# A change to a kernel

A Trainium2 kernel in raw Bass. Each change is traced through the code before it is run; then its result is given, and at the end why.

## The inputs

From the reference program:

~~~python
D_MODEL = 1024
BATCH = 1
SEQ = 256
DEPTH = 2
CHUNK = 64
Q_BLOCK = 128
HEAD_DIM = 64
EPS = 1e-6
NEG_INF = -1e30
A_HEADS = 8
A_KV_HEADS = 2
A_GROUP = A_HEADS // A_KV_HEADS
A_WINDOW = 128
A_WIN_CHUNKS = A_WINDOW // CHUNK
B_HEADS = 8
IDX_HEADS = 8
IDX_DIM = 32
TOPK_MAX = 256
C_HEADS = 8
C_Q_LORA = 384
C_KV_LORA = 256
C_NOPE = 64
C_ROPE = 32
C_V = 64
ROPE_BASE = 10000.0
NUM_BUCKETS = 32
MAX_DISTANCE = 128
N_BRANCH = 3
BRANCH_W = A_HEADS * HEAD_DIM
XA_HEADS = 4
XA_HEAD_DIM = D_MODEL // XA_HEADS
N_MEM = 256
D_FF = 3584
N_EXPERTS = 8
TOP_K_EXPERTS = 2
IN_SPLITS = (A_HEADS * HEAD_DIM, A_KV_HEADS * HEAD_DIM, A_KV_HEADS * HEAD_DIM,
             B_HEADS * HEAD_DIM, HEAD_DIM, HEAD_DIM,
             IDX_HEADS * IDX_DIM, IDX_DIM, IDX_HEADS,
             C_Q_LORA, C_KV_LORA, C_ROPE,
             N_BRANCH * D_MODEL)
IN_COLS = sum(IN_SPLITS)
kernel_name = "chunk_causal_hybrid_gated_mixers_moe"
~~~

The reference program's inputs, by name, type and shape:

~~~text
x: float32 [1, 256, 1024]
mem: float32 [1, 256, 1024]
rel_bias: float32 [32, 16]
norm_mix: float32 [2, 1024]
w_in: float32 [2, 1024, 5448]
sinks: float32 [2, 8]
mla_q_norm: float32 [2, 384]
mla_kv_norm: float32 [2, 256]
mla_w_uq: float32 [2, 384, 768]
mla_w_ukv: float32 [2, 256, 1024]
w_branch: float32 [2, 3, 512, 1024]
w_out: float32 [2, 1024, 1024]
norm_xa: float32 [2, 1024]
norm_mem: float32 [2, 1024]
xa_wq: float32 [2, 1024, 1024]
xa_wkv: float32 [2, 1024, 2048]
xa_wo: float32 [2, 1024, 1024]
norm_ffn: float32 [2, 1024]
ffn_w_gu: float32 [1, 1024, 7168]
ffn_w_down: float32 [1, 3584, 1024]
moe_w_router: float32 [1, 1024, 8]
moe_b_router: float32 [1, 8]
moe_w_gu: float32 [1, 8, 1024, 7168]
moe_w_down: float32 [1, 8, 3584, 1024]
final_norm: float32 [1024]
~~~

## The kernel

This version passes the check below. Parts that the changes do not touch are left out, as marked.

~~~python
from contextlib import ExitStack, contextmanager
import numpy as np
import concourse.bass as bass
from concourse import mybir
F32 = mybir.dt.float32
F32R = mybir.dt.float32r
I32 = mybir.dt.int32
ALU = mybir.AluOpType
ACT = mybir.ActivationFunctionType
AX = mybir.AxisListType
P = 128
S = 256
NT = S // P
D = 1024
KD = D // P
DEPTH = 2
# ... lines 17 to 20 left out
A_H, A_KV = 8, 2
# ... lines 22 to 26 left out
F = 3584
E = 8
BUCKETS = 32
# ... lines 30 to 35 left out
RAW = 2048
PIECE_SLOTS = 4
PIECE = 1024
UNITS = F // 512 * 6
PIECES = 2 * UNITS
C_IDENT, C_IOTA, C_TRI, C_ONES = 0, 128, 256, 384
C_COS, C_SIN, C_FLIP, N_CONST = 512, 544, 576, 704
def constants():
# ... lines 44 to 55 left out
    half, exact = BUCKETS // 2, BUCKETS // 4
# ... lines 57 to 61 left out
    onehot = (np.arange(BUCKETS)[:, None] == bucket[None, :]).astype(np.float32)
    return c, onehot
class Tally:
    def __init__(self, nc, ctx, known):
        self.nc, self.ctx, self.known = nc, ctx, known
        self.total, self.steps, self.per_trip = {}, {}, {}
# ... lines 68 to 72 left out
        self.total[s] = 0
        self.names[s] = name
        return s
    def mark(self, sem, *step, by=1):
        self.total[sem] += by
        self.last = (self.names[sem], self.total[sem], self.loop)
        if step:
            self.steps[step] = self.last
        return by
    def same(self, *step):
        self.steps[step] = self.last
# ... lines 84 to 86 left out
    def at(self, *step):
        if self.known is None:
            return 1
        name, value, loop = self.known[0][step]
        if loop is None or loop != self.loop:
            return value
        return self.i * self.known[1][(loop, name)] + value
    @contextmanager
    def perhaps(self):
        after = dict(self.total)
        yield
        self.total = after
# ... lines 99 to 111 left out
        before = dict(self.total)
# ... lines 113 to 117 left out
        for sem in self.total:
# ... lines 119 to 136 left out
        self.unit0, self.piece0 = unit0, piece0
        self.end = piece0 + len(self.pieces)
def plan(w):
    blocks, units, pieces, order = {}, [], [], []
# ... lines 141 to 177 left out
def mixer_stream(gu, down):
    out = []
    J = F // 512
# ... lines 181 to 192 left out
def trunk(nc, a, out, consts, onehot, known):
    with ExitStack() as ctx:
        tally = Tally(nc, ctx, known)
        mark, same, now, at, previous, final = tally.mark, tally.same, tally.now, tally.at, tally.previous, tally.final
        blocks, units, pieces, order, segments = plan(a)
# ... lines 198 to 207 left out
        hT_hi = place("hT_hi", [P, KD, S], F32R)
        hT_lo = place("hT_lo", [P, KD, S], F32R)
# ... lines 210 to 217 left out
        cst = place("cst", [P, N_CONST])
        lora_gain = place("lora_gain", [P, C_QL + C_KVL])
        stats = place("stats", [P, 96])
        sstats = place("sstats", [P, 5, NT, 4, 8])
        sinks = place("sinks", [P, DEPTH, 2, A_H])
# ... lines 223 to 252 left out
        merged = place("merged", [P, NT, D], offset=region + 56 * K1 + 512)
        gate = place("gate", [P, NT, D], offset=region + 64 * K1 + 512)
        gain = [place(f"gain{i}", [P, D], offset=region + 64 * K1 + 512 + 4 * K1 * i) for i in range(2)]
# ... lines 256 to 260 left out
        onehot_sb = place("onehot_sb", [BUCKETS, 384], offset=region)
        table_sb = place("table_sb", [BUCKETS, 16], offset=region + 2 * K1)
# ... lines 263 to 277 left out
        hid = place("hid", [P, 2, 512], offset=region + 15 * K1)
        sil = place("sil", [P, NT, 512], offset=region + 31 * K1)
        hidT_hi = place("hidT_hi", [P, 2, 4, P], F32R, offset=region + 19 * K1)
        hidT_lo = place("hidT_lo", [P, 2, 4, P], F32R, offset=region + 23 * K1)
# ... lines 282 to 292 left out
        sem = tally.semaphore
        raw_loaded = [sem(f"raw{i}_loaded") for i in range(RAW_SLOTS)]
        gain_loaded = [sem(f"gain{i}_loaded") for i in range(2)]
        bank_full = [sem(f"bank{b}_full") for b in range(8)]
        act_freed = [sem(f"bank{b}_freed_by_act") for b in range(8)]
        dve_freed = [sem(f"bank{b}_freed_by_dve") for b in range(8)]
# ... lines 299 to 302 left out
        consts_loaded = sem("consts_loaded")
        exp_ready = sem("exp_ready")
        expert_step = sem("expert_step")
        high_copied = sem("high_copied")
# ... lines 307 to 318 left out
        norm_ready = sem("norm_ready")
        out_stored = sem("out_stored")
        piece_used = sem("piece_used")
# ... lines 322 to 328 left out
        sinks_loaded = sem("sinks_loaded")
        squares_ready = sem("squares_ready")
# ... lines 331 to 338 stand in the diff
        ident = cst[:, C_IDENT:C_IDENT + P]
        def heads(ap, n):
            return ap.rearrange("p (h k) -> p h k", h=n)
        def load_unit(sp, n, src, size, l_base=None, m=None):
            slot = n % RAW_SLOTS
            if n >= RAW_SLOTS:
                if m is None:
                    sp.wait_ge(low_ready, last_piece[n - RAW_SLOTS] + 1)
                else:
                    sp.wait_ge(low_ready, now(low_ready, l_base + 2 * (m - RAW_SLOTS) + 2))
            sp.dma_start(raw[:, slot, 0:size].rearrange("p (k n) -> p k n", k=src.shape[1]), src).then_inc(
                raw_loaded[slot], mark(raw_loaded[slot], "raw", n, by=16))
# ... lines 351 to 357 left out
        class Splitter:
            def __init__(self, eng, high):
                self.eng, self.high, self.next = eng, high, 0
            def one(self, p, unit, off, size):
                slot, ps = unit % RAW_SLOTS, p % PIECE_SLOTS
                src = raw[:, slot, off:off + size]
# ... lines 364 to 379 left out
            def dense(self, p, n):
                for q in range(p, p + n):
                    self.one(q, U0 + (q - P0) // 2, PIECE * ((q - P0) % 2), PIECE)
            def through(self, l, name, b, ahead=0):
                self.to(min(blocks[(l, name, b)].end + ahead, self.limit(l)))
            def upto(self, l, name, b, k):
                self.to(min(blocks[(l, name, b)].piece0 + k + 2, self.limit(l)))
# ... lines 387 to 457 left out
        J = F // 512
        def fill(pe, b, reader):
            if tally.total[b, "act"]:
                pe.wait_ge(act_freed[b], now(act_freed[b], tally.total[b, "act"]))
            if tally.total[b, "dve"]:
                pe.wait_ge(dve_freed[b], now(dve_freed[b], tally.total[b, "dve"]))
            tally.total[b, reader] += 1
        MIXERS = {
            "experts": (1, segments[1][0], segments[1][1], E, 0),
            "experts2": (1, segments[1][0] + UNITS * E, segments[1][1] + PIECES * E, E, 1),
        }
        U0, P0 = segments[0][:2]
        HALF_SQ = 84
# ... lines 471 to 477 stand in the diff
                    fill(pe, t, "dve")
# ... lines 479 to 495 stand in the diff
                pe.wait_ge(low_ready, at("low", p))
                for hi, lo, c, b, st, en in jobs:
# ... lines 498 to 535 stand in the diff
                    sp_.one(q, U0 + (q - P0) // 2, PIECE * ((q - P0) % 2), PIECE)
            def silu(g, free):
                act.wait_ge(piece_used, at(g, "G"))
                act.wait_ge(rstd_ready, at(0, "ffn", "rstd"))
                for t in range(NT):
                    if free:
                        act.wait_ge(dve_freed[2 + t], free[t])
                    act.activation(sil[:, t], bank[t][:, :], ACT.Silu, scale=rstd(0, "ffn", t)).then_inc(act_freed[t], mark(act_freed[t], g, "silu", t))
            def high_hidden(g):
                for t in range(NT):
                    act.wait_ge(bank_full[t], at(g, "hid", t))
# ... lines 547 to 551 left out
            with tally.trips(act, "dense", J - 1):
# ... lines 553 to 560 left out
        def dense_dve(dve, sp_):
# ... lines 562 to 568 left out
                    dve.scalar_tensor_tensor(hid[:, t], bank[2 + t][:, :], rstd(0, "ffn", t), sil[:, t], ALU.mult, ALU.mult).then_inc(
                        dve_freed[2 + t], mark(dve_freed[2 + t], g, "act", t))
            def low_hidden(g):
                for t in range(NT):
                    dve.wait_ge(high_copied, at("hi", g, "hid", t))
                    dve.tensor_tensor(hidT_lo[:, t], heads(bank[t][:, :], 4), hidT_hi[:, t].bitcast(F32),
                                      ALU.subtract).then_inc(dve_freed[t], mark(dve_freed[t], "lo", g, "hid", t))
            pieces(P0 + 2, 6)
            times_up("dense first")
            with tally.trips(dve, "dense", J - 1):
                pieces(P0 + 8, 8)
                low_hidden("dense")
                pieces(P0 + 16, 2)
                times_up("dense")
                pieces(P0 + 18, 2)
# ... lines 584 to 599 stand in the diff
                pe.wait_ge(norm_ready, at(1, "ffn", "normed", 1))
            for half in range(2):
                b = 7 - half
                fill(pe, b, "dve")
                for i in range(4):
                    for t in range(NT):
                        ins = pe.matmul(bank[b][:, i * P:(i + 1) * P], h[:, t, (4 * half + i) * P:(4 * half + i + 1) * P],
                                        pick[:, t], start=t == 0, stop=t == NT - 1)
                ins.then_inc(bank_full[b], mark(bank_full[b], g, "gather", which, half))
# ... lines 609 to 622 left out
        def mixer_pe(pe, g):
# ... lines 624 to 631 left out
            with tally.trips(pe, g, trips):
                q = [0]
                def piece(acts, k_of, outs, first, last):
                    p = p0 + q[0]
                    q[0] += 1
                    pe.wait_ge(high_ready, at("high", p))
                    hi, lo = acts
                    for c in range(PIECE // 512):
                        k = k_of(c)
                        wh = whi[:, p % PIECE_SLOTS, 512 * c:512 * c + 512]
                        o = bank[outs[c]][:, :]
                        pe.matmul(o, hi[:, k], wh, start=first and (c == 0 or outs[0] != outs[1]), stop=False)
                        pe.matmul(o, lo[:, k], wh, start=False, stop=False)
                    pe.wait_ge(low_ready, at("low", p))
                    for c in range(PIECE // 512):
                        wl = wlo[:, p % PIECE_SLOTS, 512 * c:512 * c + 512]
                        en = last and (c == 1 or outs[0] != outs[1])
                        ins = pe.matmul(bank[outs[c]][:, :], hi[:, k_of(c)], wl, start=False, stop=en)
                        if en and c == 0:
                            ins.then_inc(bank_full[4], mark(bank_full[4], g, "out0"))
                    ins.then_inc(piece_used, mark(piece_used, "used", p))
                def columns(name, j, b):
                    fill(pe, b, "act" if name == "G" else "dve")
                    for i in range(4):
                        piece((xg_hi, xg_lo), lambda c: 2 * i + c, (b, b), i == 0, i == 3)
                    same(g, name, j)
                def down(j):
                    pe.wait_ge(dve_freed[HID_BANK[j]], at("lo", g, "hid", j))
                    if j == 0:
                        fill(pe, 4, "act")
                        fill(pe, 5, "dve")
                    for i in range(4):
                        piece((hidT_hi[:, j % 2], hidT_lo[:, j % 2]), lambda c: i, (4, 5), j == 0 and i == 0, j == J - 1 and i == 3)
# ... lines 665 to 738 left out
        def mixer_dve(dve, sp_, g):
# ... lines 740 to 758 left out
            def add_back(which):
                for t in range(NT):
                    for nb in range(2):
                        b = BACK[t][nb]
                        dve.wait_ge(bank_full[b], at(g, "back", which, t, nb))
                        cs = slice(512 * nb, 512 * nb + 512)
# ... lines 765 to 811 left out
        def route(dve):
# ... lines 813 to 815 left out
                dve.scalar_tensor_tensor(rt[:, 0, t], bank[7][:, t * E:(t + 1) * E], rstd(1, "ffn", t), r_bias[:, :],
                                         ALU.mult, ALU.add).then_inc(*((dve_freed[7], mark(dve_freed[7], "logits")) if t else
                                                                       (vector_step, mark(vector_step))))
# ... lines 819 to 875 left out
            for rnd in range(2):
                dve.tensor_scalar(tab[:, rnd, 0:E, 0:2].rearrange("p e t -> p t e"), rt[:, 10], -float(P * rnd), None, ALU.add).then_inc(
# ... lines 878 to 881 left out
                dve.wait_ge(vector_step, tally.total[vector_step])
            dve.tensor_scalar(more[:, :], rs[:, 10:11], P + 0.5, None, ALU.is_gt).then_inc(more_known, mark(more_known, "more"))
# ... lines 884 to 894 stand in the diff
                while units[n] is not None:
                    src, k0, ku, col, width = units[n]
# ... lines 897 to 906 stand in the diff
                for m in range(2):
                    load_unit(sp, n + m, view[:, bass.ds(k + 2 * m, 2), :], RAW, base, None if base is None else m0 + m)
            def expert_trip(g, expert):
                l, u0, p0, trips, rnd = MIXERS[g]
                stream = mixer_stream(a["moe_w_gu"][0], a["moe_w_down"][0])
                for m, (_, _, _, src, row, ku, col, width) in enumerate(stream):
# ... lines 913 to 923 stand in the diff
                expert_trip("experts", i)
            def store_out(g):
                for t in range(NT):
                    sp.wait_ge(y_normed, at(g, "fin", "y", t))
                    sp.dma_start(out.rearrange("b (t p) d -> p (b t) d", p=P)[:, t:t + 1, :], y_out[:, t:t + 1, :]).then_inc(
                        out_stored, mark(out_stored, g, "out_stored", t, by=16))
            sp.wait_ge(more_known, at("more"))
            again = sp.value_load(more[0:1, 0:1], min_val=0, max_val=1)
            store_out("experts")
            with tally.perhaps(), sp.If(again > 0):
                sp.wait_ge(out_stored, at("experts", "out_stored", 1))
# ... lines 935 to 941 left out
        def _(pool):
            pool.dma_start(sinks[:, :, 0, :], a["sinks"].partition_broadcast(P)).then_inc(
                sinks_loaded, mark(sinks_loaded, "sinks", by=16))
            pool.memset(stats[:, 95:96], -0.5).then_inc(pool_step, mark(pool_step, "half"))
            pool.wait_ge(pool_step, at("half"))
            def load_gain(i, key, src):
                pool.dma_start(gain[i][:, :], src.partition_broadcast(P)).then_inc(
                    gain_loaded[i], mark(gain_loaded[i], *key, by=16))
            def power(key, cols):
                pool.wait_ge(mean_ready, at(*key, "ms"))
                c0, n = cols
                pool.tensor_tensor(stats[:, c0 + 2 * n:c0 + 3 * n], stats[:, c0 + n:c0 + 2 * n],
# ... lines 954 to 960 stand in the diff
            pool.memset(biasA[0:64, :, 0:64], NEG).then_inc(pool_step, mark(pool_step, "maskA0"))
# ... lines 962 to 1062 left out
        def _(act):
# ... lines 1064 to 1067 left out
            def half_square(l, q, t):
                cs = slice(512 * q, 512 * q + 512)
                act.activation(merged[:, t, cs], x[:, t, cs], ACT.Square, accum_out=half_sq(l, q, t)).then_inc(
                    squares_ready, mark(squares_ready, l, "ffn", "half", q, t))
            def norm_sums(l, name, src, junk):
                c0, n = cols(l, name)
                if tally.total[squares_ready]:
                    act.wait_ge(squares_ready, tally.total[squares_ready])
                for t in range(NT):
                    square((l, name, "ssq", t), src[:, t, :], junk[:, t, :], c0 + t)
# ... lines 1078 to 1081 left out
            def to_high(l, name, hi, halves=(0, 1)):
                for q in halves:
                    for t in range(NT):
                        transposed_high((l, name, t, q), hi, 4 * q, t, 4 + 2 * t + q)
# ... lines 1086 to 1112 left out
            def weighed_high(l, m, t):
                act.wait_ge(bank_full[PV_BANK[t]], at(l, m, "pv", t))
                if t == 0 and m != "A":
                    act.wait_ge(piece_used, at("lin", l, "YA" if m == "B" else "YB", 1, 1))
                act.activation(oT_hi[:, :, t * P:(t + 1) * P], heads(bank[PV_BANK[t]][:, :], 4), ACT.Copy).then_inc(
                    high_copied, mark(high_copied, l, m, "oT_hi", t))
# ... lines 1119 to 1121 left out
            def relu(l, t):
                for r in range(4):
# ... lines 1124 to 1146 stand in the diff
                evac(l, "PA", 1, 0, lambda b: pa1(b, 0))
                if l == 0:
# ... lines 1149 to 1275 left out
                sp_.upto(l, "XO", 1, 0)
                if tally.total[squares_ready]:
                    act.wait_ge(squares_ready, tally.total[squares_ready])
                for t in range(NT):
                    act.wait_ge(dve_freed[lin_bank(l, "XO", 0, t)], at("merge", l, "XO", 0, t))
                    half_square(l, 0, t)
# ... lines 1282 to 1289 stand in the diff
                to_high(l, "T3", hT_hi, (1,))
                if l:
# ... lines 1292 to 1315 left out
        def _(pe):
            def linear(l, name, b, hi, lo, *turned, first=0, last=None):
                blk = blocks[(l, name, b)]
                w_ = blk.width
                outs = [bank[lin_bank(l, name, b, t)][:, 0:w_] for t in range(NT)]
                if first == 0:
                    for t in range(NT):
                        fill(pe, lin_bank(l, name, b, t),
                             "act" if name[0] == "G" else "dve" if name in BOTH_DVE else ("act", "dve")[t])
                for n_, (u, off, k0, kp) in list(enumerate(blk.pieces))[first:last]:
                    p = blk.piece0 + n_
                    pe.wait_ge(high_ready, at("high", p))
                    for t in range(NT):
                        if turned and k0 % 4 == 0:
                            pe.wait_ge(high_copied, at("hi", l, *turned, t, k0 // 4))
                        for kk in range(kp):
                            pe.matmul(outs[t], hi[:, k0 + kk, t * P:(t + 1) * P], whi[:, p % PIECE_SLOTS, kk * w_:(kk + 1) * w_],
                                      start=k0 + kk == 0, stop=False)
                    for t in range(NT):
                        if turned and k0 % 4 == 0:
                            pe.wait_ge(dve_freed[4 + 2 * t + k0 // 4], at("lo", l, *turned, t, k0 // 4))
                        for kk in range(kp):
                            pe.matmul(outs[t], lo[:, k0 + kk, t * P:(t + 1) * P], whi[:, p % PIECE_SLOTS, kk * w_:(kk + 1) * w_],
                                      start=False, stop=False)
                    pe.wait_ge(low_ready, at("low", p))
                    for kk in range(kp):
                        k = k0 + kk
                        wl = wlo[:, p % PIECE_SLOTS, kk * w_:(kk + 1) * w_]
                        for t in range(NT):
                            ts = slice(t * P, (t + 1) * P)
                            ins = pe.matmul(outs[t], hi[:, k, ts], wl, start=False, stop=k == blk.kt - 1)
                            if k == blk.kt - 1 and t == 0:
                                ins.then_inc(
                                    bank_full[lin_bank(l, name, b, 0)], mark(bank_full[lin_bank(l, name, b, 0)], "lin", l, name, b, 0))
                    ins.then_inc(piece_used, mark(piece_used, "used", p))
                if last in (None, len(blk.pieces)):
                    same("lin", l, name, b, 1)
# ... lines 1353 to 1357 left out
            def turn_all(l, name, src, sem, step, halves=(0, 1)):
                for q in halves:
                    for t in range(NT):
                        pe.wait_ge(sem, at(*step(q, t)))
                        turn([(src[:, t, (4 * q + i) * P:(4 * q + i + 1) * P], P, i * P) for i in range(4)],
                             4 + 2 * t + q, "dve", l, name, t, q)
# ... lines 1364 to 1380 left out
            def weigh(l, m, t, v_of, groups):
# ... lines 1382 to 1392 left out
                ins.then_inc(bank_full[b], mark(bank_full[b], l, m, "pv", t))
# ... lines 1394 to 1400 left out
                    ins.then_inc(bank_full[4 + r], mark(bank_full[4 + r], l, "IB", t, r))
            pe.wait_ge(table_loaded, at("table"))
# ... lines 1403 to 1420 stand in the diff
                for i, (b, _, _) in enumerate(TA(l)):
                    if i < 2:
# ... lines 1423 to 1577 left out
                def weigh_x(t, q):
# ... lines 1579 to 1590 left out
                    ins.then_inc(bank_full[b], mark(bank_full[b], l, "X", "pv", t, q))
                linear(l, "XV", 1, mT_hi, mT_lo, last=2)
                turn_xprobs(0)
                linear(l, "XV", 1, mT_hi, mT_lo, first=2, last=3)
                turn_xprobs(1)
# ... lines 1596 to 1605 stand in the diff
                if l:
                    def router(hi, lo, k, st, en):
                        return pe.matmul(bank[0][0:E, 0:S], hi[:, k], lo[:, k], start=st, stop=en)
                    pe.wait_ge(router_low, at("r_lo"))
                    fill(pe, 0, "act")
                    for q in range(2):
                        if q:
                            turn_all(l, "T3", h, norm_ready, lambda q, t: (l, "ffn", "h", q, t), (1,))
                        for t in range(NT):
                            pe.wait_ge(high_copied, at("hi", l, "T3", t, q))
# ... lines 1616 to 1630 left out
                    tri, ones = cst[:, C_TRI:C_TRI + P], cst[:, C_ONES:C_ONES + P]
# ... lines 1632 to 1634 left out
                    pe.matmul(bank[6][:, 16:24], ones, rt[:, 5, 0], start=True, stop=False)
                    pe.matmul(bank[6][:, 16:24], ones, rt[:, 5, 1], start=False, stop=True).then_inc(
# ... lines 1637 to 1643 stand in the diff
                mixer_pe(pe, "experts2")
            pe.drain()
        @block.vector
        def _(dve):
# ... lines 1648 to 1672 left out
            def times_gain(l, name, q, t):
                cs = slice(512 * q, 512 * q + 512)
                if name == "XO":
                    dve.wait_ge(dve_freed[lin_bank(l, "XO", q, t)], at("merge", l, "XO", q, t))
                dve.tensor_tensor(h[:, t, cs], x[:, t, cs], gain[0][:, cs], ALU.mult).then_inc(
                    norm_ready, mark(norm_ready, l, "ffn" if name == "XO" else name, "h", q, t))
# ... lines 1679 to 1684 left out
            def to_low(l, name, hi, lo, halves=(0, 1)):
                for q in halves:
                    for t in range(NT):
                        transposed_low((l, name, t, q), hi, lo, 4 * q, t, 4 + 2 * t + q)
# ... lines 1689 to 1693 left out
                    ins = dve.tensor_scalar(dst, src, rstd(l, "mix", t), None, ALU.mult) if name in FROM_X else dve.tensor_copy(dst, src)
                    if i == len(ps) - 1:
                        ins.then_inc(dve_freed[bk], mark(dve_freed[bk], "evac", l, name, b, t))
            def scaled_scores(l, m, t, heads_of, buf, bias, scale):
                nk = NK[t]
                j0 = S - nk
                for b, hs in heads_of:
# ... lines 1701 to 1707 left out
                    src = heads(bank[b][:, 0:n * nk], n)
# ... lines 1709 to 1755 left out
            def merge(l, name, b, t, first):
# ... lines 1757 to 1759 left out
                cs = slice(512 * b, 512 * b + 512)
# ... lines 1761 to 1763 left out
                else:
                    dve.tensor_tensor(gate[:, t, cs], bank[bk][:, 0:512], gate[:, t, cs], ALU.mult).then_inc(
                        dve_freed[bk], mark(dve_freed[bk], "gated", l, name, b, t))
                    dve.wait_ge(dve_freed[bk], at("gated", l, name, b, t))
                    dve.tensor_tensor(merged[:, t, cs], merged[:, t, cs], gate[:, t, cs], ALU.add).then_inc(
                        merged_ready, mark(merged_ready, "merge", l, name, b, t))
            def add_to_x(l, name, b, t):
                bk = lin_bank(l, name, b, t)
                dve.wait_ge(summed(l, name, b, t), at("lin", l, name, b, t))
# ... lines 1773 to 1781 stand in the diff
                for n_, hh in enumerate([r + 4 * g for r in range(4) for g in range(2)]):
                    r, g = hh % 4, hh // 4
                    if g == 0:
                        dve.wait_ge(relu_ready, at(l, "relu", t, r))
                    src = bank[4 + r][:, g * nk:(g + 1) * nk]
# ... lines 1787 to 1799 left out
            def topk(l, t, name, b, k):
# ... lines 1801 to 1807 left out
                        sp_.toward(l, name, b, k)
                dve.tensor_scalar(sc, sc, 0.5 * TAKEN, NEG, ALU.is_gt, ALU.mult).then_inc(
# ... lines 1810 to 1822 stand in the diff
                evac(l, "PA", 0, 1, lambda b: [(tokAB[:, 1, 0:512], b[:, 0:512], 1.0)])
                evac(l, "PA", 1, 1, lambda b: pa1(b, 1))
# ... lines 1825 to 1828 left out
                                        heads(bank[4 + j][:, :], 2)).then_inc(dve_freed[4 + j], mark(dve_freed[4 + j], "biasB", j))
                sp_.upto(l, "PB", 0, 1)
# ... lines 1831 to 1836 stand in the diff
                sp_.upto(l, "PB", 1, 2)
                scaled_scores(l, "A", 1, pair_banks(1), smA[1], biasA, HD ** -0.5)
                sp_.upto(l, "PC", 0, 0)
                evac(l, "PB", 1, 1, lambda b: pb1(b, 1))
# ... lines 1841 to 1997 left out
                dve.wait_ge(gain_loaded[0], at(l, "ffn", "gain"))
                for t in range(NT):
                    add_to_x(l, "XO", 0, t)
                for t in range(NT):
                    times_gain(l, "XO", 0, t)
                sp_.through(l, "XO", 1)
# ... lines 2004 to 2011 stand in the diff
                c0, _ = cols(l, "ffn")
                for q in range(2):
                    for t in range(NT):
                        dve.wait_ge(squares_ready, at(l, "ffn", "half", q, t))
                c = HALF_SQ + 4 * l
                dve.tensor_tensor(stats[:, c0:c0 + 2], stats[:, c:c + 2], stats[:, c + 2:c + 4], ALU.add).then_inc(
                    vector_step, mark(vector_step))
                dve.wait_ge(vector_step, tally.total[vector_step])
                dve.tensor_scalar(stats[:, c0 + 2:c0 + 4], stats[:, c0:c0 + 2], 1.0 / D, EPS, ALU.mult, ALU.add).then_inc(
                    mean_ready, mark(mean_ready, l, "ffn", "ms"))
                to_low(l, "T3", hT_hi, hT_lo, (1,))
                if l:
                    dve.wait_ge(rstd_ready, at(l, "ffn", "rstd"))
                    for t in range(NT):
                        dve.tensor_scalar(h[:, t, :], h[:, t, :], rstd(l, "ffn", t), None, ALU.mult).then_inc(
                            norm_ready, mark(norm_ready, l, "ffn", "normed", t))
                if l:
                    route(dve)
# ... lines 2030 to 2039 stand in the diff
                    dve.wait_ge(squares_ready, at(g, "fin", "ssq", t))
                    dve.tensor_scalar(stats[:, c + 2 + t:c + 3 + t], stats[:, c + t:c + t + 1], 1.0 / D, EPS, ALU.mult,
                                      ALU.add).then_inc(mean_ready, mark(mean_ready, g, "fin", "ms", t))
                dve.wait_ge(gain_loaded[0], at("fin", "gain"))
                for t in range(NT):
                    dve.wait_ge(rstd_ready, at(g, "fin", "rstd", t))
                    dve.scalar_tensor_tensor(y_out[:, t, :], x[:, t, :], stats[:, c + 4 + t:c + 5 + t], gain[0][:, :],
                                             ALU.mult, ALU.mult).then_inc(y_normed, mark(y_normed, g, "fin", "y", t))
# ... lines 2048 to 2058 left out
def build(fresh, shapes):
    known = None
    for _ in range(2):
        nc = fresh()
        a = {n: nc.dram_tensor(f"in_{n}", shapes[n], F32, kind="ExternalInput").ap() for n in _INS}
        consts = nc.dram_tensor("in_consts", [P, N_CONST], F32, kind="ExternalInput").ap()
        onehot = nc.dram_tensor("in_onehot", [BUCKETS, 384], F32, kind="ExternalInput").ap()
        out = nc.dram_tensor("out", [1, S, D], F32, kind="ExternalOutput").ap()
        tally = trunk(nc, a, out, consts, onehot, known)
# ... lines 2068 to 2077 left out
~~~

## The check

Each version is built for the chip and then run in the instruction-level simulator with its race detector on. The run must end, and the outputs must be finite and agree with the reference within bounds. A version can fail by a data race, a semaphore race, a deadlock, NaN or inf, wrong values, a read of memory that it has not written, or a refusal by the build. The simulator fills memory that was never written with NaN and refuses most reads of bytes that still belong to an earlier tile.

## Change 1, to the kernel above

~~~diff
--- before.py
+++ after.py
@@ -331,8 +331,9 @@
         table_loaded = sem("table_loaded")
         top_ready = sem("top_ready")
         vector_step = sem("vector_step")
-        x_loaded = sem("x_loaded")
-        x_settled = sem("x_settled")
+        x_loaded = [sem(f"x{q}_loaded") for q in range(2)]
+        ident_loaded = sem("ident_loaded")
+        first_gain_loaded = sem("first_gain_loaded")
         y_normed = sem("y_normed")
         bias_dram = nc.dram_tensor("bias_by_difference", [16, 384], F32, kind="Internal")
         bank = [ctx.enter_context(nc.psum_tensor(f"bank{b}", [P, 512], F32)) for b in range(8)]
@@ -471,7 +472,7 @@
         def half_sq(l, q, t):
             c = HALF_SQ + 4 * l + 2 * q + t
             return stats[:, c:c + 1]
-        def dense_pe(pe, turn_rest):
+        def dense_pe(pe, turn_rest, turn_next):
             def turn_hidden(g, ready):
                 for t in range(NT):
                     pe.wait_ge(dve_freed[2 + t], ready[t])
@@ -479,17 +480,23 @@
                     for i in range(4):
                         ins = pe.transpose(bank[t][:, i * P:(i + 1) * P], hid[:, t, i * P:(i + 1) * P], ident)
                     ins.then_inc(bank_full[t], mark(bank_full[t], g, "hid", t))
-            def piece(p, jobs, half=None):
+            def piece(p, jobs, half=None, hidden=None):
                 pe.wait_ge(high_ready, at("high", p))
                 if half is not None:
                     for t in range(NT):
                         pe.wait_ge(high_copied, at("hi", 0, "T3", t, half))
+                if hidden is not None:
+                    for t in range(NT):
+                        pe.wait_ge(high_copied, at("hi", hidden, "hid", t))
                 for hi, lo, c, b, st, en in jobs:
                     wh = whi[:, p % PIECE_SLOTS, 512 * c:512 * c + 512]
                     pe.matmul(bank[b][:, :], hi, wh, start=st, stop=False)
                 if half is not None:
                     for t in range(NT):
                         pe.wait_ge(dve_freed[4 + 2 * t + half], at("lo", 0, "T3", t, half))
+                if hidden is not None:
+                    for t in range(NT):
+                        pe.wait_ge(dve_freed[t], at("lo", hidden, "hid", t))
                 for hi, lo, c, b, st, en in jobs:
                     wh = whi[:, p % PIECE_SLOTS, 512 * c:512 * c + 512]
                     pe.matmul(bank[b][:, :], lo, wh, start=False, stop=False)
@@ -498,38 +505,51 @@
                     wl = wlo[:, p % PIECE_SLOTS, 512 * c:512 * c + 512]
                     ins = pe.matmul(bank[b][:, :], hi, wl, start=False, stop=en)
                 ins.then_inc(piece_used, mark(piece_used, "used", p))
-            def columns(p, b0, i, first=None):
-                piece(p + i, [(hT_hi[:, 2 * i + c, t * P:(t + 1) * P], hT_lo[:, 2 * i + c, t * P:(t + 1) * P], c, b0 + t,
+            def columns(p, b0, i, half=None):
+                piece(p, [(hT_hi[:, 2 * i + c, t * P:(t + 1) * P], hT_lo[:, 2 * i + c, t * P:(t + 1) * P], c, b0 + t,
                                i == 0 and c == 0, i == 3 and c == 1) for c in range(2) for t in range(NT)],
-                      None if first is None else i // 2)
-            def gate_up(g, p, between=None):
+                      half)
+            def gate_up_first(g, p):
+                for b0, reader in ((0, "act"), (2, "dve")):
+                    for t in range(NT):
+                        fill(pe, b0 + t, reader)
+                for n_, (b0, i) in enumerate(((0, 0), (0, 1), (2, 0), (2, 1), (0, 2), (0, 3), (2, 2), (2, 3))):
+                    if n_ == 2:
+                        turn_rest()
+                    columns(p + n_, b0, i, None if b0 else i // 2)
+                    if i == 3:
+                        same(g, "GU"[b0 // 2])
+            def gate_up(g, p, between):
                 for b0, reader in ((0, "act"), (2, "dve")):
                     for t in range(NT):
                         fill(pe, b0 + t, reader)
                     for i in range(4):
-                        if g == "dense first" and b0 == 0 and i == 2:
-                            turn_rest()
-                        columns(p + 2 * b0, b0, i, 0 if g == "dense first" and b0 == 0 else None)
-                        if b0 and i == 1 and between:
+                        columns(p + 2 * b0 + i, b0, i)
+                        if b0 and i == 1:
                             turn_hidden(g, between)
                     same(g, "GU"[b0 // 2])
-            def down(g, p, last):
-                for t in range(NT):
-                    pe.wait_ge(dve_freed[t], at("lo", g, "hid", t))
+            def down(g, p):
                 for i in range(4):
-                    piece(p + i, [(hidT_hi[:, t, i], hidT_lo[:, t, i], c, 4 + 2 * t + c, False, last and i == 3)
-                                  for c in range(2) for t in range(NT)])
-            gate_up("dense first", P0)
+                    piece(p + i, [(hidT_hi[:, t, i], hidT_lo[:, t, i], c, 4 + 2 * t + c, False, False)
+                                  for c in range(2) for t in range(NT)], None, None if i else g)
+            def down_last(g, p):
+                for c in range(2):
+                    for n_ in range(2):
+                        if c and n_:
+                            turn_next()
+                        piece(p + 2 * c + n_, [(hidT_hi[:, t, 2 * n_ + k], hidT_lo[:, t, 2 * n_ + k], k, 4 + 2 * t + c, False, n_ == 1 and k == 1)
+                                               for k in range(2) for t in range(NT)], None, None if c or n_ else g)
+                    same("dense", "out", c)
+            gate_up_first("dense first", P0)
             pe.wait_ge(expert_step, at("dense", "zero"))
             for b in range(4, 8):
                 fill(pe, b, "dve")
                 pe.matmul(bank[b][:, :], hidT_hi[:, 0, 0], hT_hi[:, 0:2, :], start=True, stop=False)
             with tally.trips(pe, "dense", J - 1):
                 gate_up("dense", P0 + 8, [previous("dense", "act", t) for t in range(NT)])
-                down("dense", P0 + 16, False)
+                down("dense", P0 + 16)
             turn_hidden("dense last", [final("dense", "act", t) for t in range(NT)])
-            down("dense last", P0 + PIECES - 4, True)
-            same("dense", "out")
+            down_last("dense last", P0 + PIECES - 4)
         def dense_act(act, sp_):
             def pieces(p, n):
                 for q in range(p, p + n):
@@ -584,16 +604,15 @@
             pieces(P0 + PIECES - 4, 2)
             low_hidden("dense last")
             pieces(P0 + PIECES - 2, 2)
-            dve.wait_ge(piece_used, at("dense", "out"))
+        def dense_out(dve, c):
+            dve.wait_ge(piece_used, at("dense", "out", c))
+            cs = slice(512 * c, 512 * c + 512)
             for t in range(NT):
-                for c in range(2):
-                    b = 4 + 2 * t + c
-                    cs = slice(512 * c, 512 * c + 512)
-                    dve.tensor_tensor(x[:, t, cs], bank[b][:, :], x[:, t, cs], ALU.add).then_inc(
-                        dve_freed[b], mark(dve_freed[b], "dense", "added", t, c))
+                b = 4 + 2 * t + c
+                dve.tensor_tensor(x[:, t, cs], bank[b][:, :], x[:, t, cs], ALU.add).then_inc(
+                    dve_freed[b], mark(dve_freed[b], "dense", "added", t, c))
             for t in range(NT):
-                for c in range(2):
-                    dve.wait_ge(dve_freed[4 + 2 * t + c], at("dense", "added", t, c))
+                dve.wait_ge(dve_freed[4 + 2 * t + c], at("dense", "added", t, c))
         def gather_pe(pe, g, which):
             pe.wait_ge(expert_step, at(g, "pick", which))
             if which == "first":
@@ -884,11 +903,13 @@
         block = ctx.enter_context(nc.Block())
         @block.sync
         def _(sp):
-            sp.dma_start(onehot_sb[:, :], onehot).then_inc(table_loaded, mark(table_loaded, "onehot", by=16))
-            sp.dma_start(table_sb[:, :], a["rel_bias"]).then_inc(table_loaded, mark(table_loaded, "table", by=16))
-            sp.dma_start(x[:, :, :], a["x"].rearrange("b (t p) d -> p (b t) d", p=P)).then_inc(
-                x_loaded, mark(x_loaded, "x_in", by=16))
-            sp.dma_start(cst[:, :], consts).then_inc(consts_loaded, mark(consts_loaded, "consts", by=16))
+            x_in = a["x"].rearrange("b (t p) d -> p (b t) d", p=P)
+            sp.dma_start(ident, consts[:, C_IDENT:C_IDENT + P]).then_inc(ident_loaded, mark(ident_loaded, "ident", by=16))
+            sp.dma_start(x[:, :, 0:512], x_in[:, :, 0:512]).then_inc(x_loaded[0], mark(x_loaded[0], "x_in", 0, by=16))
+            sp.dma_start(gain[0][:, :], a["norm_mix"][0].partition_broadcast(P)).then_inc(
+                first_gain_loaded, mark(first_gain_loaded, 0, "mix", "gain", by=16))
+            sp.dma_start(x[:, :, 512:1024], x_in[:, :, 512:1024]).then_inc(x_loaded[1], mark(x_loaded[1], "x_in", 1, by=16))
+            sp.wait_ge(x_loaded[0], at("x_in", 0))
             n = 0
             def straight(l):
                 nonlocal n
@@ -897,10 +918,13 @@
                     view = src.rearrange("(k p) n -> p k n", p=P)[:, k0:k0 + ku, col:col + width]
                     load_unit(sp, n, view, ku * width)
                     n += 1
-            def dense_gu(j, n, base=None, m0=0):
+                    if n == 1:
+                        sp.dma_start(cst[:, C_IDENT + P:], consts[:, C_IDENT + P:]).then_inc(
+                            consts_loaded, mark(consts_loaded, "consts", by=16))
+            def dense_gu(j, n, base=None, m0=0, halves=(0, 1, 0, 1), sides=(0, 0, 1, 1)):
                 view = a["ffn_w_gu"].rearrange("e (k p) n -> p (e k) n", p=P)
                 for m in range(4):
-                    src = view[:, 4 * (m % 2):4 * (m % 2) + 4, bass.ds(512 * j + F * (m // 2), 512)]
+                    src = view[:, 4 * halves[m]:4 * halves[m] + 4, bass.ds(512 * j + F * sides[m], 512)]
                     load_unit(sp, n + m, src, RAW, base, None if base is None else m0 + m)
             def dense_down(k, n, base=None, m0=0):
                 view = a["ffn_w_down"].rearrange("e (k p) n -> p (e k) n", p=P)
@@ -913,11 +937,13 @@
                     view = src[bass.ds(expert, 1)].rearrange("e (k p) n -> p (e k) n", p=P)[:, row // P:row // P + ku, col:col + width]
                     load_unit(sp, u0 + m, view, ku * width, p0, m)
             straight(0)
-            dense_gu(0, U0)
+            dense_gu(0, U0, halves=(0, 0, 1, 1), sides=(0, 1, 0, 1))
             with tally.trips(sp, "dense", J - 1) as i:
                 dense_gu(i + 1, U0 + 4, P0 + 8, 0)
                 dense_down(4 * i, U0 + 8, P0 + 8, 4)
-            dense_down(4 * (J - 1), U0 + UNITS - 2)
+            for c in range(2):
+                load_unit(sp, U0 + UNITS - 2 + c, a["ffn_w_down"].rearrange("e (k p) n -> p (e k) n", p=P)
+                          [:, 4 * (J - 1):4 * J, 512 * c:512 * c + 512], RAW)
             n += UNITS
             straight(1)
             with tally.trips(sp, "experts", E) as i:
@@ -954,7 +980,6 @@
                                               stats[:, 95:96].to_broadcast([P, n]), ALU.pow).then_inc(
                                                   rstd_ready, mark(rstd_ready, *key, "rstd"))
                 pool.wait_ge(rstd_ready, at(*key, "rstd"))
-            load_gain(0, (0, "mix", "gain"), a["norm_mix"][0])
             power((0, "mix"), cols(0, "mix"))
             for j in range(4):
                 pool.wait_ge(act_freed[4 + j], at("biasA", j))
@@ -1124,23 +1149,30 @@
                     act.wait_ge(bank_full[4 + r], at(l, "IB", t, r))
                     v = bank[4 + r][:, 0:2 * NK[t]]
                     act.activation(v, v, ACT.Relu, scale=(I_D * I_H) ** -0.5).then_inc(relu_ready, mark(relu_ready, l, "relu", t, r))
+            act.dma_start(onehot_sb[:, :], onehot).then_inc(table_loaded, mark(table_loaded, "onehot", by=16))
+            act.dma_start(table_sb[:, :], a["rel_bias"]).then_inc(table_loaded, mark(table_loaded, "table", by=16))
             act.wait_ge(bank_full[4], at("bias_vec"))
             act.activation(bias_vec[:, :], bank[4][0:16, 0:384], ACT.Copy).then_inc(
                 act_freed[4], mark(act_freed[4], "bias_vec_out"))
             act.wait_ge(act_freed[4], at("bias_vec_out"))
             act.dma_start(bias_dram.ap(), bias_vec[:, :]).then_inc(bias_stored, mark(bias_stored, "bias_stored", by=16))
             for l in range(DEPTH):
-                if l == 0:
-                    act.wait_ge(x_loaded, at("x_in"))
-                else:
-                    act.wait_ge(x_settled, at("x_moved", l - 1, 1))
-                sp_.through(l, "PA", 0)
-                to_high(l, "T1", hT_hi)
-                norm_sums(l, "mix", x, merged)
+                sp_.upto(l, "PA", 0, -1)
+                to_high(l, "T1", hT_hi, (0,))
+                sp_.upto(l, "PA", 0, 0)
+                to_high(l, "T1", hT_hi, (1,))
                 if l == 0:
                     act.wait_ge(bias_stored, at("bias_stored"))
                     act.dma_start(bias_rows[:, :, :], bass.AP(tensor=bias_dram.ap().tensor, offset=0, ap=[[1, P], [384, 16], [1, S]])
                                    ).then_inc(bias_loaded, mark(bias_loaded, "bias_rows", by=16))
+                sp_.through(l, "PA", 0)
+                if l == 0:
+                    act.wait_ge(x_loaded[1], at("x_in", 1))
+                else:
+                    for t in range(NT):
+                        for c in range(2):
+                            act.wait_ge(dve_freed[4 + 2 * t + c], at("dense", "added", t, c))
+                norm_sums(l, "mix", x, merged)
                 sp_.upto(l, "PB", 0, 0)
                 act.wait_ge(rstd_ready, at(l, "mix", "rstd"))
                 evac(l, "PA", 0, 0, lambda b: [(tokAB[:, 0, 0:512], b[:, 0:512], 1.0)])
@@ -1282,8 +1314,9 @@
                 sp_.through(l, "XO", 1)
                 if not l:
                     sp_.dense(P0, 2)
+                act.wait_ge(piece_used, at("used", blocks[(l, "XO", 1)].piece0 + 1))
+                to_high(l, "T3", hT_hi, (0,))
                 act.wait_ge(piece_used, at("lin", l, "XO", 1, 1))
-                to_high(l, "T3", hT_hi, (0,))
                 for t in range(NT):
                     act.wait_ge(dve_freed[lin_bank(l, "XO", 1, t)], at("merge", l, "XO", 1, t))
                     half_square(l, 1, t)
@@ -1403,18 +1436,22 @@
             fill(pe, 4, "act")
             pe.matmul(bank[4][0:16, 0:384], table_sb[:, :], onehot_sb[:, :], start=True,
                       stop=True).then_inc(bank_full[4], mark(bank_full[4], "bias_vec"))
-            pe.wait_ge(consts_loaded, at("consts"))
+            pe.wait_ge(ident_loaded, at("ident"))
             for l in range(DEPTH):
-                turn_all(l, "T1", h, norm_ready, lambda q, t: (l, "mix", "h", q, t))
-                linear(l, "PA", 0, hT_hi, hT_lo, "T1")
+                if l == 0:
+                    turn_all(l, "T1", h, norm_ready, lambda q, t: (l, "mix", "h", q, t), (0,))
+                linear(l, "PA", 0, hT_hi, hT_lo, "T1", last=1)
+                turn_all(l, "T1", h, norm_ready, lambda q, t: (l, "mix", "h", q, t), (1,))
+                linear(l, "PA", 0, hT_hi, hT_lo, "T1", first=1)
                 linear(l, "PA", 1, hT_hi, hT_lo)
+                linear(l, "PB", 0, hT_hi, hT_lo, last=1)
                 if l == 0:
+                    pe.wait_ge(consts_loaded, at("consts"))
                     pe.wait_ge(bias_loaded, at("bias_rows"))
                     for j in range(8):
                         fill(pe, 4 + j % 4, ("act", "dve")[j // 4])
                         pe.matmul(bank[4 + j % 4][:, :], cst[:, C_FLIP:C_FLIP + P], bias_rows[:, 2 * j:2 * j + 2, :], start=True,
                                   stop=True).then_inc(bank_full[4 + j % 4], mark(bank_full[4 + j % 4], "bias", j))
-                linear(l, "PB", 0, hT_hi, hT_lo, last=1)
                 for t in range(NT):
                     pe.wait_ge(freed[t][lin_bank(l, "PA", 0, t)], at("evac", l, "PA", 0, t))
                     pe.wait_ge(freed[t][lin_bank(l, "PA", 1, t)], at("evac", l, "PA", 1, t))
@@ -1596,10 +1633,10 @@
                 weigh_x(0, 0)
                 linear(l, "XV", 1, mT_hi, mT_lo, first=3)
                 weigh_x(1, 0)
-                linear(l, "XO", 0, hT_hi, hT_lo, "X", "pv", last=2)
+                linear(l, "XO", 0, hT_hi, hT_lo, "X", "pv", last=1)
                 weigh_x(0, 1)
                 weigh_x(1, 1)
-                linear(l, "XO", 0, hT_hi, hT_lo, "X", "pv", first=2)
+                linear(l, "XO", 0, hT_hi, hT_lo, "X", "pv", first=1)
                 linear(l, "XO", 1, hT_hi, hT_lo, last=2)
                 turn_all(l, "T3", h, norm_ready, lambda q, t: (l, "ffn", "h", q, t), (0,))
                 linear(l, "XO", 1, hT_hi, hT_lo, first=2)
@@ -1637,7 +1674,8 @@
                         bank_full[6], mark(bank_full[6], "places"))
                     mixer_pe(pe, "experts")
                 else:
-                    dense_pe(pe, lambda: turn_all(0, "T3", h, norm_ready, lambda q, t: (0, "ffn", "h", q, t), (1,)))
+                    dense_pe(pe, lambda: turn_all(0, "T3", h, norm_ready, lambda q, t: (0, "ffn", "h", q, t), (1,)),
+                             lambda: turn_all(1, "T1", h, norm_ready, lambda q, t: (1, "mix", "h", q, t), (0,)))
             pe.wait_ge(more_known, at("more"))
             again = pe.value_load(more[0:1, 0:1], min_val=0, max_val=1)
             with tally.perhaps(), pe.If(again > 0):
@@ -1773,9 +1811,6 @@
                 cs = slice(512 * b, 512 * b + 512)
                 dve.tensor_tensor(x[:, t, cs], bank[bk][:, 0:512], x[:, t, cs], ALU.add).then_inc(
                     dve_freed[bk], mark(dve_freed[bk], "merge", l, name, b, t))
-            dve.wait_ge(sinks_loaded, at("sinks"))
-            dve.tensor_scalar(sinks[:, :, 1, :], sinks[:, :, 0, :], -1.0, None, ALU.mult).then_inc(vector_step, mark(vector_step))
-            dve.wait_ge(vector_step, tally.total[vector_step])
             def index_scores(l, t):
                 nk = NK[t]
                 sc = score[:, t, 0:nk]
@@ -1810,13 +1845,20 @@
                     mask_ready, mark(mask_ready, l, "topk", t))
             for l in range(DEPTH):
                 if l == 0:
-                    dve.wait_ge(x_loaded, at("x_in"))
-                dve.wait_ge(gain_loaded[0], at(l, "mix", "gain"))
-                for q in range(2):
+                    dve.wait_ge(first_gain_loaded, at(l, "mix", "gain"))
+                    for q in range(2):
+                        dve.wait_ge(x_loaded[q], at("x_in", q))
+                        for t in range(NT):
+                            times_gain(l, "mix", q, t)
+                sp_.upto(l, "PA", 0, -1)
+                to_low(l, "T1", hT_hi, hT_lo, (0,))
+                if l:
+                    dense_out(dve, 1)
                     for t in range(NT):
-                        times_gain(l, "mix", q, t)
+                        times_gain(l, "mix", 1, t)
+                sp_.upto(l, "PA", 0, 0)
+                to_low(l, "T1", hT_hi, hT_lo, (1,))
                 sp_.through(l, "PA", 0)
-                to_low(l, "T1", hT_hi, hT_lo)
                 norm_ms(l, "mix")
                 sp_.upto(l, "PB", 0, 0)
                 dve.wait_ge(rstd_ready, at(l, "mix", "rstd"))
@@ -1831,6 +1873,10 @@
                 take_out(l, "TA", TA(l))
                 sp_.upto(l, "PB", 1, 0)
                 evac(l, "PB", 0, 1, lambda b: [(tokAB[:, 1, 0:512], b[:, 0:512], 1.0)])
+                if l == 0:
+                    dve.wait_ge(sinks_loaded, at("sinks"))
+                    dve.tensor_scalar(sinks[:, :, 1, :], sinks[:, :, 0, :], -1.0, None, ALU.mult).then_inc(vector_step, mark(vector_step))
+                    dve.wait_ge(vector_step, tally.total[vector_step])
                 dve.wait_ge(pool_step, at("maskA"))
                 scaled_scores(l, "A", 0, pair_banks(0), smA[0], biasA, HD ** -0.5)
                 masked_max(l, "A", 0, 8, P, smA[0], True)
@@ -2004,8 +2050,8 @@
                 if not l:
                     sp_.dense(P0, 2)
                     dve.memset(hidT_hi[:, 0, 0].bitcast(F32), 0.0).then_inc(expert_step, mark(expert_step, "dense", "zero"))
+                to_low(l, "T3", hT_hi, hT_lo, (0,))
                 add_to_x(l, "XO", 1, 0)
-                to_low(l, "T3", hT_hi, hT_lo, (0,))
                 times_gain(l, "XO", 1, 0)
                 add_to_x(l, "XO", 1, 1)
                 times_gain(l, "XO", 1, 1)
@@ -2030,10 +2076,11 @@
                     mixer_dve(dve, sp_, "experts")
                 else:
                     dense_dve(dve, sp_)
+                    dense_out(dve, 0)
+                    dve.wait_ge(gain_loaded[0], at(1, "mix", "gain"))
+                    for t in range(NT):
+                        times_gain(1, "mix", 0, t)
                 sp_.next = segments[l][1] + PIECES * segments[l][2]
-                if l == 0:
-                    for t in range(NT):
-                        dve.tensor_copy(sstats[:, 4, t, 3, 4:5], x[:, t, 0:1]).then_inc(x_settled, mark(x_settled, "x_moved", l, t))
             def final_norm(g):
                 c = FIN_COLS[g]
                 for t in range(NT):
~~~

### Trace

1. The diff, in its order:
 - Semaphores: `x_loaded` becomes two, `x_settled` goes, `ident_loaded` and `first_gain_loaded` arrive.
 - `dense_pe`: hidden waits move into `piece`. `gate_up_first` interleaves banks 0/1 and 2/3. `down_last` goes column half by column half. `turn_next` is called inside it.
 - `dense_out(dve, c)` adds banks 4,6 (c=0) or 5,7 (c=1) into `x`.
 - `sp`: ident, two halves of `x`, gain, then the other constants after the first unit. First dense units and last two down units are reordered.
 - `pool`: first `load_gain` removed.
 - `act`: table DMAs; T1 in halves; earlier `bias_rows` DMA; new waits before `norm_sums`; T3 half 0 after XO 1's second piece.
 - `pe`: T1 in halves, bias matmuls after PB 0's first piece, XO 0 split at 1.
 - `dve`: sinks negation moved, T1 in halves, `to_low` T3 earlier, early `times_gain(1, "mix", 0, t)`.

2. Start-up loads. Does anything read `x` before both halves land? DVE waits `x_loaded[q]` before each `times_gain` half. ACT waits only `x_loaded[1]`, then squares the whole row. But ACT has already run `to_high(l, "T1", hT_hi, (0,))`, which follows PE transposes of `h`, which follow DVE's wait on `x_loaded[0]`. Both halves are therefore ordered before the squares.

3. Constants. `ident` is columns 0..127, the later DMA writes columns 128..703; they do not overlap. PE waits `ident_loaded` before T1 and `consts_loaded` before reading `C_FLIP`. In `straight`, `n == 1` holds once only, after the first unit. Other readers of cos and sin lie in omitted lines; nothing printed shows one before the bias matmuls.

4. Table and gain. Two ACT DMAs give `table_loaded` 32, and `at("table")` was the second mark, 32; the full total is awaited. ACT issues both before `act.wait_ge(bank_full[4], at("bias_vec"))`, so PE gets its table. The first gain has its own semaphore and DVE waits it. Later `gain_loaded[0]` values are recomputed by the tally because the pool mark is gone.

5. T1 in layer 0. PA 0 has four pieces of two k each. `last=1` reads k 0,1 after T1 half 0 (banks 4,6). Half 1 goes to banks 5,7. `first=1` runs k0=2, 4, 6, and at k0=4 it waits half 1. ACT splits piece 0, copies half 0, splits piece 1, copies half 1, then pieces 2,3; DVE does the same. Four slots are free at the start. No cycle.

6. Bias matmuls later on PE. Can PB 0's first piece wait for something behind the bias copies? ACT and DVE both run `sp_.upto(l, "PB", 0, 0)` before their PA evacuations, and the first piece needs no more than that. The PA evacuations also come before the bias copies on ACT, so a `fill` that needs them is satisfied. `bias_rows` is loaded after `bias_stored`, and PE waits `bias_loaded`.

7. First dense gate/up. Units U0..U0+3 now hold G k0-3, U k0-3, G k4-7, U k4-7. Pieces P0..P0+7 are (0,0),(0,1),(2,0),(2,1),(0,2),(0,3),(2,2),(2,3), which matches exactly. `turn_rest` still precedes P0+2. Half 1 is waited at P0+4, in a G piece, before U uses it. Start is at i=0, c=0, stop at i=3, c=1.

8. `same(g, "G")` now falls on P0+5 instead of P0+3. Could ACT wait in `silu("dense first")` before it has split P0+4 and P0+5? DVE is safe: `pieces(P0 + 2, 6)` precedes `times_up("dense first")`. ACT's order is in omitted lines 547 to 551. Four slots allow it to be that far ahead, but the printed lines do not decide it. This stays a residual risk.

9. Down pieces in the loop. `piece(..., hidden=g)` waits `high_copied` before hi matmuls and `dve_freed[t]` "lo" before lo matmuls. Only the first of the four pieces needs them, since PE is in order. `hidT_hi` is rewritten only after later transposes on PE fill the banks, and the skill's TensorE page says matmuls complete in program order.

10. `down_last`. Unit UNITS-2+c holds four k-tiles of columns 512c. Piece n_ has k 2n_ and 2n_+1 at slot columns 0 and 512; operands are `hidT[:, t, 2 * n_ + k]`, bank 4+2t+c. Correct. `load_unit` gets [P,4,512], 2048 values.

11. Does `turn_next` deadlock? PE: pieces -4, -3 finish "out 0"; piece -2; then T1 half 0 waits `norm_ready` and frees of banks 4,6. DVE: splits -2 and -1 first (slots released by -6 and -5), then `dense_out(0)` waits only "out 0", adds banks 4,6, waits the adds, waits the gain and writes `h` half 0. PE then transposes, and runs piece -1, giving "out 1". DVE needs layer 1 piece 0 low (slot of -4, used), `to_low` half 0, then `dense_out(1)`. The chain is acyclic. Banks 5,7 keep their open groups while 4,6 are restarted; has_written clearing is per bank, so they are untouched. When the pool loads layer 1's gain is left out; its DVE consumer formerly also stood before any layer 1 work.

12. WAR on `h` and `hT` at that place. `h` was last read by `turn_rest`, before "out 0". `hT_hi` was last read by the final `gate_up`, before the T1 transposes that ACT waits for. `hT_lo` follows `high_copied`. For `x`, ACT waits all four "added" marks before `norm_sums`, which replaces `x_settled`.

13. XO and T3. XO 0's piece 0 needs k 0,1 only; k0=4 still waits the second weigh. Whether a split ahead of `weigh_x(0, 1)` needs XO 0's piece 1 freed is in omitted lines. For T3, XO 1's pieces 0,1 read `hT` k 0..3, exactly what T3 half 0 overwrites. ACT waits `"used", piece0 + 1`, and pieces 2,3 read k 4..7. `to_low` follows `high_copied`. DVE has finished all splits for XO 1 before `to_low`, so PE can finish those pieces.

14. Sinks: the negation stands before `masked_max(l, "A", 0, ...)`, with its semaphore wait. The `sinks_loaded` wait moves with it.

15. Forecast. No printed line shows a fault. The riskiest new access is T3 half 0 overwriting `hT_hi` while XO 1 is still running, closed by `act.wait_ge(piece_used, at("used", blocks[(l, "XO", 1)].piece0 + 1))`. What remains is a possible deadlock where ACT's or the splitter's order is unseen (steps 8 and 13). A pass is the likelier result.

Verdict before the run: it passes the check (chance of passing: 77 in 100).

### Result

The version passed the check. It also gave the right result on a Trainium2 chip.

## Why change 1 passed

A near version failed with a semaphore race:

~~~text
SemaphoreRace: SP (I-143) waits for semaphore $166 x_loaded >= 16, which can be met by SP (I-139) (incremented it to 16) and also by SP (I-141) (incremented it to 32): on hardware the wait may pass after either.
~~~

From that version to this one (the hunks that bear on the fault; 2 others are left out):

~~~diff
--- before.py
+++ after.py
@@ -332,5 +332,7 @@
         top_ready = sem("top_ready")
         vector_step = sem("vector_step")
-        x_loaded = sem("x_loaded")
+        x_loaded = [sem(f"x{q}_loaded") for q in range(2)]
+        ident_loaded = sem("ident_loaded")
+        first_gain_loaded = sem("first_gain_loaded")
         y_normed = sem("y_normed")
         bias_dram = nc.dram_tensor("bias_by_difference", [16, 384], F32, kind="Internal")
@@ -903,10 +905,10 @@
         def _(sp):
             x_in = a["x"].rearrange("b (t p) d -> p (b t) d", p=P)
-            sp.dma_start(ident, consts[:, C_IDENT:C_IDENT + P]).then_inc(consts_loaded, mark(consts_loaded, "ident", by=16))
-            sp.dma_start(x[:, :, 0:512], x_in[:, :, 0:512]).then_inc(x_loaded, mark(x_loaded, "x_in", 0, by=16))
+            sp.dma_start(ident, consts[:, C_IDENT:C_IDENT + P]).then_inc(ident_loaded, mark(ident_loaded, "ident", by=16))
+            sp.dma_start(x[:, :, 0:512], x_in[:, :, 0:512]).then_inc(x_loaded[0], mark(x_loaded[0], "x_in", 0, by=16))
             sp.dma_start(gain[0][:, :], a["norm_mix"][0].partition_broadcast(P)).then_inc(
-                gain_loaded[0], mark(gain_loaded[0], 0, "mix", "gain", by=16))
-            sp.dma_start(x[:, :, 512:1024], x_in[:, :, 512:1024]).then_inc(x_loaded, mark(x_loaded, "x_in", 1, by=16))
-            sp.wait_ge(x_loaded, at("x_in", 0))
+                first_gain_loaded, mark(first_gain_loaded, 0, "mix", "gain", by=16))
+            sp.dma_start(x[:, :, 512:1024], x_in[:, :, 512:1024]).then_inc(x_loaded[1], mark(x_loaded[1], "x_in", 1, by=16))
+            sp.wait_ge(x_loaded[0], at("x_in", 0))
             n = 0
             def straight(l):
@@ -1844,7 +1846,7 @@
             for l in range(DEPTH):
                 if l == 0:
-                    dve.wait_ge(gain_loaded[0], at(l, "mix", "gain"))
+                    dve.wait_ge(first_gain_loaded, at(l, "mix", "gain"))
                     for q in range(2):
-                        dve.wait_ge(x_loaded, at("x_in", q))
+                        dve.wait_ge(x_loaded[q], at("x_in", q))
                         for t in range(NT):
                             times_gain(l, "mix", q, t)
~~~

The place where the near version broke is the split load of `x`. Two DMAs now carry the halves, and SP, DVE and ACT wait for them separately. Each half has its own counter in `x_loaded = [sem(f"x{q}_loaded") for q in range(2)]`. A wait for 16 on one can be met only by that half's DMA, as in `sp.wait_ge(x_loaded[0], at("x_in", 0))` and `dve.wait_ge(x_loaded[q], at("x_in", q))`.

The near version put both DMAs on one `x_loaded`. Its message names SP I-143 waiting for 16, with I-139 raising the count to 16 and I-141 to 32. I-139 is likely the first half, I-141 the second and I-143 the `sp.wait_ge`. DVE's wait for the first half read the same counter. The message shows the rule: a wait must not be satisfiable by an increment that it did not count, unless that increment is ordered after the wait or after the increments that it counted. The Trainium skill's DMA page gives the reason: engines finish independently, so two DMAs in flight on one semaphore can mix their increments, and 16 need not mean that the first half landed.

`table_loaded` still counts two DMAs, but its wait is for the full 32, which needs both. The chip result covers the passing version; no chip run of the near version is shown.

The trace in hindsight. The forecast was right. The recount agrees: `same(g, "G")` moves from P0+3 to P0+5, the table total is 32, T1 half 0 takes banks 4 and 6 while 5 and 7 stay open, and the layer 1 first piece reuses the slot of piece -4.

Step 2 closed the `x` ordering through the separate `x_loaded[q]` waits, and step 4 noted the full table total and the first gain's own semaphore. Neither said that one shared counter for the two `x` halves would make the wait for 16 ambiguous, so the key protection was only partly named. Steps 6, 8, 11 and 13 leaned on left-out lines; the passing run settles the deadlock doubts of 8 and 13 for the checker.

To carry over. When one load is split into DMAs in flight together and a consumer waits for only the first, check that this wait counts on a semaphore no other of those DMAs increments. A shared semaphore is sound where the wait is for the full total.
